# A change to a kernel

A Trainium2 kernel in Tile. Each change is traced through the code before it is run; then its result is given, and at the end why.

## The inputs

From the reference program:

~~~python
D_MODEL = 2048
BATCH = 1
SEQ = 256
DEPTH = 2
HEAD_DIM = 128
MIX_WIDTH = D_MODEL
ATTN_HEADS = (MIX_WIDTH // 2) // HEAD_DIM
ATTN_WIDTH = ATTN_HEADS * HEAD_DIM
GMLP_WIDTH = MIX_WIDTH - ATTN_WIDTH
GMLP_GROUPS = 8
GMLP_GROUP_DIM = GMLP_WIDTH // GMLP_GROUPS
CHUNK = 128
DILATED_BRANCHES = ((128, 1), (512, 4), (2048, 16))
ROPE_THETA = 10000.0
D_FF = 4 * D_MODEL
NORM_EPS = 1e-6
LN_EPS = 1e-5
IN_WIDTH = 3 * ATTN_WIDTH + 2 * GMLP_WIDTH
kernel_name = "hybrid_dilated_attn_gmlp_trunk"
_drawn_inputs = setup_inputs
def setup_inputs(seed: int = 0) -> dict:
    key = jax.random.key(seed)
    ks = jax.random.split(key, 13)
    f32 = jnp.float32
    nrm = lambda k, shape, s: jax.random.normal(k, shape, f32) * s
    return {
        "x": nrm(ks[0], (BATCH, SEQ, D_MODEL), 1.0),
        "norm1_g": 1.0 + nrm(ks[1], (DEPTH, D_MODEL), 0.02),
        "w_in": nrm(ks[2], (DEPTH, D_MODEL, IN_WIDTH), D_MODEL ** -0.5),
        "gmlp_ln_g": 1.0 + nrm(ks[3], (DEPTH, GMLP_GROUPS, GMLP_GROUP_DIM), 0.02),
        "gmlp_ln_b": nrm(ks[4], (DEPTH, GMLP_GROUPS, GMLP_GROUP_DIM), 0.02),
        "w_spatial": nrm(ks[5], (DEPTH, GMLP_GROUPS, CHUNK, CHUNK), CHUNK ** -0.5),
        "b_spatial": 1.0 + nrm(ks[6], (DEPTH, GMLP_GROUPS, CHUNK), 0.1),
        "w_out": nrm(ks[7], (DEPTH, MIX_WIDTH, D_MODEL), MIX_WIDTH ** -0.5),
        "norm2_g": 1.0 + nrm(ks[8], (DEPTH, D_MODEL), 0.02),
        "w_up": nrm(ks[9], (DEPTH, D_MODEL, D_FF), D_MODEL ** -0.5),
        "w_down": nrm(ks[10], (DEPTH, D_FF, D_MODEL), D_FF ** -0.5),
        "final_g": 1.0 + nrm(ks[11], (D_MODEL,), 0.02),
    }
def setup_inputs(seed=0):
    import zlib
    import numpy as np
    out = dict(_drawn_inputs(seed))
    spreads = {}
    factors = {'norm1_g': 3.218, 'gmlp_ln_g': 7.991, 'gmlp_ln_b': 8.0, 'final_g': 8.41, 'norm2_g': 8.0}
    for name, (base, spread) in spreads.items():
        noise = np.random.default_rng([zlib.crc32(name.encode()), seed]).standard_normal(out[name].shape)
        drawn = base * np.exp(spread * noise) if base else spread * noise
        out[name] = __import__('jax').numpy.asarray(drawn.astype(out[name].dtype))
    for name, factor in factors.items():
        out[name] = (out[name] * factor).astype(out[name].dtype)
    return out
~~~

## The kernel

This version passes the check below.

~~~python
import math
from contextlib import ExitStack
import concourse.bass as bass
import concourse.tile as tile
from concourse import mybir
from concourse._compat import with_exitstack
F32 = mybir.dt.float32
F32R = mybir.dt.float32r
I32 = mybir.dt.int32
AF = mybir.ActivationFunctionType
OP = mybir.AluOpType
AX = mybir.AxisListType
P = 128
D = 2048
S = 256
DEPTH = 2
KC = D // P
NH = 8
AW = NH * P
INW = 5 * AW
DFF = 4 * D
NORM_EPS = 1e-6
LN_EPS = 1e-5
SCALE = P ** -0.5
GC0 = math.sqrt(2.0 / math.pi)
GC1 = GC0 * 0.044715
MAGIC = float(0x5F3759DF)
BRANCHES = ((128, 1), (512, 4), (2048, 16))
NEG = -1.0e30
RAW_BUFS = 4
SUB_BUFS = 7
AHEAD = 5
BUDGET = 1.2
def constants():
    import numpy as np
    half = P // 2
    inv = (10000.0 ** (-np.arange(half, dtype=np.float64) / half)).astype(np.float32)
    ang = (np.arange(S, dtype=np.float32)[:, None] * inv[None, :]).astype(np.float64)
    cos, sin = np.cos(ang).T, np.sin(ang).T
    cos = np.concatenate([cos, cos], 0)
    sin = np.concatenate([-sin, sin], 0)
    d = P + np.arange(P)[:, None] - np.arange(2 * P)[None, :]
    n = np.zeros(d.shape)
    for window, dilation in BRANCHES:
        n += (d >= 0) & (d <= window) & (d % dilation == 0)
    mask = np.where(n > 0, np.log(np.maximum(n, 1)), NEG)
    tri = np.triu(np.ones((P, P)))
    return np.concatenate([cos, sin, mask, tri, np.eye(P)], 1).astype(np.float32)
@with_exitstack
def trunk(ctx: ExitStack, tc: tile.TileContext, layout, xT, consts, gains, w, b_sp, w_sp, out):
    nc = tc.nc
    ctx.enter_context(tc.manual_schedule())
    cp = ctx.enter_context(tc.tile_pool(name="cp", bufs=1))
    wp = ctx.enter_context(tc.tile_pool(name="wp", bufs=1))
    tp = ctx.enter_context(tc.tile_pool(name="tp", bufs=1))
    pacc = ctx.enter_context(tc.tile_pool(name="pacc", bufs=2, space=bass.MemoryType.PSUM))
    paux = ctx.enter_context(tc.tile_pool(name="paux", bufs=4, space=bass.MemoryType.PSUM))
    vec, act, pe = nc.vector, nc.scalar, nc.tensor
    def t32(name, shape, bufs=1, tag=None):
        return tp.tile([P, *shape], F32, name=name, tag=tag or name, bufs=bufs)
    def acc_banks():
        return pacc.tile([P, 2, 512], F32, name="acc", tag="acc")
    def aux_bank():
        return paux.tile([P, 512], F32, name="aux", tag="aux")
    class Sub:
        def __init__(self, *spec):
            self.i = len(layout)
            self.kc, self.n = spec[-2:]
            layout.append(spec)
        def load(self, parts):
            self.raw = wp.tile([P, 1024], F32, name="raw", tag="raw", bufs=RAW_BUFS)
            m = 1024 // parts
            for j in range(parts):
                nc.sync.dma_start(self.raw[:, j * m:(j + 1) * m], w[self.i][:, j * m:(j + 1) * m])
        def split(self, parts):
            hi = wp.tile([P, 1024], F32R, name="hi", tag="hi", bufs=SUB_BUFS)
            lo = wp.tile([P, 1024], F32R, name="lo", tag="lo", bufs=SUB_BUFS)
            m = 1024 // parts
            for j in range(parts):
                r = slice(j * m, (j + 1) * m)
                act.activation(hi[:, r], self.raw[:, r], AF.Copy)
                vec.tensor_tensor(lo[:, r], self.raw[:, r], hi[:, r].bitcast(F32), op=OP.subtract)
            self.hi = hi.rearrange("p (k n) -> p k n", n=self.n)
            self.lo = lo.rearrange("p (k n) -> p k n", n=self.n)
    con = cp.tile([P, 1024], F32, name="con")
    cols = cp.tile([P, (2 * DEPTH + 1) * KC + 2 * DEPTH * NH], F32, name="cols")
    g_all = cols[:, 0:(2 * DEPTH + 1) * KC].rearrange("p (a b) -> p a b", b=KC)
    lnb = cols[:, (2 * DEPTH + 1) * KC:].rearrange("p (a b c) -> p a b c", a=DEPTH, b=2)
    cos, sin = con[:, 0:256], con[:, 256:512]
    mask, tri, ident = con[:, 512:768], con[:, 768:896], con[:, 896:1024]
    ones = cp.tile([P, P], F32, name="ones")
    x = cp.tile([P, KC, S], F32, name="x")
    hs = cp.tile([P, KC, 2, S], F32R, name="hs")
    queue, due = [], []
    now = [0]
    def later(delay, cost, fn):
        queue.append((now[0] + delay, cost, fn))
    def soon(delay, fn):
        due.append((now[0] + delay, fn))
    def run_queue(budget):
        for item in [i for i in due if i[0] <= now[0]]:
            due.remove(item)
            item[1]()
        while queue and queue[0][0] <= now[0] and budget > 0:
            _, cost, fn = queue.pop(0)
            budget -= cost
            fn()
    def run_until(done):
        while not done():
            queue.pop(0)[2]()
    def flush():
        while due:
            due.pop(0)[1]()
        run_until(lambda: not queue)
    class Norm:
        def __init__(self, g):
            self.g = g
            self.acc = []
        def chunks(self, c, n=2):
            for j in range(c, c + n):
                act.activation(hs[:, j, 0, :], x[:, j, :], AF.Copy, scale=g_all[:, self.g, j:j + 1])
                vec.scalar_tensor_tensor(hs[:, j, 1, :], x[:, j, :], g_all[:, self.g, j:j + 1],
                                         hs[:, j, 0, :].bitcast(F32), op0=OP.mult, op1=OP.subtract)
        def square(self, c, alone=False):
            sq = t32("nsq", [2, S], tag="cross", bufs=2) if self.acc else t32("nacc", [2, S])
            act.activation(sq, x[:, c:c + 2, :], AF.Square)
            if not self.acc or alone:
                self.acc.append(sq)
            else:
                vec.tensor_tensor(self.acc[0], self.acc[0], sq, op=OP.add)
        def factor(self):
            ps = aux_bank()
            for tt in range(2):
                n = 0
                for a in self.acc:
                    for j in range(2):
                        n += 1
                        pe.matmul(ps[:, tt:tt + 1], lhsT=a[:, j, tt * P:(tt + 1) * P], rhs=ones[:, 0:1],
                                  start=(tt == 0 and n == 1), stop=(n == 2 * len(self.acc)), skip_group_check=True)
            self.r = t32("nr", [2])
            rsqrt(vec, self.r, ps[:, 0:2], 1.0 / D, NORM_EPS, [2])
            self.diag = t32("ndiag", [2, P])
            for tt in range(2):
                vec.tensor_scalar(self.diag[:, tt, :], ident, self.r[:, tt:tt + 1], None, op0=OP.mult)
        def spread(self, copy=True):
            self.ps = aux_bank()
            pe.matmul(self.ps[:, 0:S], lhsT=ones, rhs=self.diag.rearrange("p a b -> p (a b)"), start=True, stop=True)
            if not copy:
                return
            self.R = t32("nR", [S])
            act.activation(self.R, self.ps[:, 0:S], AF.Copy)
    def rsqrt(e, y, src, scale, eps, shape):
        tag = "x".join(map(str, shape))
        v = t32("rv", shape, tag=f"rv{tag}")
        t = t32("rt", shape, tag=f"rt{tag}")
        vec.tensor_scalar(v, src, scale, eps, op0=OP.mult, op1=OP.add)
        vec.tensor_scalar(t.bitcast(I32), v.bitcast(I32), 1, None, op0=OP.logical_shift_right)
        e.tensor_scalar(y.bitcast(I32), t.bitcast(I32), -1.0, MAGIC, op0=OP.mult, op1=OP.add)
        for _ in range(3):
            e.tensor_tensor(t, y, y, op=OP.mult)
            e.tensor_tensor(t, t, v, op=OP.mult)
            e.tensor_scalar(t, t, -0.5, 1.5, op0=OP.mult, op1=OP.add)
            e.tensor_tensor(y, y, t, op=OP.mult)
    steps = []
    def transposed(name, l, row0, nk, col0, ncols, moving, after, between=None):
        order = [(c, k) for c in range(0, ncols, 256) for k in range(0, nk, 4)]
        if between:
            h = nk // 8
            order[h:2 * h], order[2 * h:3 * h] = order[2 * h:3 * h], order[h:2 * h]
        accs = {}
        for n, (c, k0) in enumerate(order):
            if between and n == nk // 4:
                mark(between)
            wt = Sub(name, l, row0 + k0 * P, col0 + c, 4, 256)
            def mm(wt=wt, k0=k0, c=c):
                if k0 == 0:
                    accs[c] = acc_banks()
                for cb in range(2):
                    ps = accs[c][:, cb, :]
                    for k in range(4):
                        xs = moving(k0 + k)
                        pe.matmul(ps, lhsT=wt.hi[:, k, cb * P:(cb + 1) * P], rhs=xs.rearrange("p a b -> p (a b)"),
                                  start=(k0 + k == 0), stop=False, skip_group_check=True)
                        pe.matmul(ps[:, S:], lhsT=wt.lo[:, k, cb * P:(cb + 1) * P], rhs=xs[:, 0, :],
                                  start=False, stop=(k0 + k == nk - 1), skip_group_check=True)
            steps.append((wt, mm, (lambda c=c: after(c, accs[c])) if k0 + 4 == nk else None))
    def natural(name, l, col0, ncols, after):
        for c in range(0, ncols, 512):
            acc = [None]
            for k0 in range(0, KC, 2):
                wt = Sub(name, l, k0 * P, col0 + c, 2, 512)
                def mm(wt=wt, k0=k0, acc=acc):
                    if k0 == 0:
                        acc[0] = acc_banks()
                    for k in range(2):
                        for tt in range(2):
                            xh = hs[:, k0 + k, 0, tt * P:(tt + 1) * P]
                            xl = hs[:, k0 + k, 1, tt * P:(tt + 1) * P]
                            hi, lo = wt.hi[:, k, :], wt.lo[:, k, :]
                            ps = acc[0][:, tt, :]
                            pe.matmul(ps, lhsT=xh, rhs=hi, start=(k0 + k == 0), stop=False)
                            pe.matmul(ps, lhsT=xh, rhs=lo, start=False, stop=False)
                            pe.matmul(ps, lhsT=xl, rhs=hi, start=False, stop=(k0 + k == KC - 1))
                steps.append((wt, mm, (lambda c=c, acc=acc: after(c, acc[0])) if k0 + 2 == KC else None))
    def mark(fn):
        steps.append((None, fn, None))
    def from_hs(k):
        return hs[:, k, :, :]
    def from_tiles(tiles, n):
        return lambda k: tiles[k // n][0][:, k % n, :, :]
    def new_half(cell):
        cell[0] = tp.tile([P, NH, 2, S], F32R, name="half", tag="half", bufs=2)
    def gelu(z, u, then):
        act.activation(u, z, AF.Square)
        def inner():
            vec.scalar_tensor_tensor(u, u, GC0 / (4 * GC1), z, op0=OP.add, op1=OP.mult)
            act.activation(u, u, AF.Tanh, scale=8 * GC1)
            soon(1, outer)
        def outer():
            then(u, z)
        soon(1, inner)
    def joined(z, ps, scale=1.0):
        cross = t32("cross", [2, S], bufs=2)
        act.activation(cross, ps[:, :, S:], AF.Copy, scale=scale)
        if scale == 1.0:
            vec.tensor_tensor(z, cross, ps[:, :, 0:S], op=OP.add)
        else:
            vec.scalar_tensor_tensor(z, ps[:, :, 0:S], scale, cross, op0=OP.mult, op1=OP.add)
    def update(norm, c, ps, final, last):
        vec.tensor_tensor(x[:, c:c + 2, :], x[:, c:c + 2, :], ps[:, :, 0:S], op=OP.add)
        vec.tensor_tensor(x[:, c:c + 2, :], x[:, c:c + 2, :], ps[:, :, S:], op=OP.add)
        if final:
            if not last:
                norm.chunks(c)
            norm.square(c, last and c == KC - 2)
    def layer(l, n1, n2, n3, last):
        par = {}
        def start():
            sb = t32("spb", [NH, P])
            nc.scalar.dma_start(sb, bass.AP(tensor=b_sp.tensor, offset=b_sp.offset + l * AW,
                                            ap=[[0, P], [P, NH], [1, P]]))
            ws = tp.tile([P, NH, P], F32, name="wsp", tag="wsp", bufs=1)
            nc.scalar.dma_start(ws, w_sp[l])
            par["spb"], par["wsp"] = sb, ws
            nc.gpsimd.tensor_tensor(ws, ws, tri[:, None, :].to_broadcast([P, NH, P]), op=OP.mult)
            par["vt"] = t32("vt", [2, AW])
            par["heads"] = par["normed"] = 0
        def shift():
            for i in range(2):
                ps = aux_bank()
                pe.matmul(ps, lhsT=ones, rhs=par["wsp"][:, 4 * i:4 * i + 4, :].rearrange("p a b -> p (a b)"),
                          start=True, stop=True)
                for g in range(4 * i, 4 * i + 4):
                    sb = par["spb"][:, g, :]
                    vec.scalar_tensor_tensor(sb, ps[:, (g - 4 * i) * P:(g - 4 * i + 1) * P], lnb[:, l, 1, g:g + 1], sb,
                                             op0=OP.mult, op1=OP.add)
        mark(start)
        mix_a, mix_g = [None], [None]
        qk = {}
        def after_v(c, ps):
            for tt in range(2):
                act.activation(par["vt"][:, tt, c:c + 512], ps[:, tt, :], AF.Copy, scale=n1.r[:, tt:tt + 1])
        def rope():
            n1.spread()
            n1.cos, n1.sin = t32("cosR", [S]), t32("sinR", [S])
            vec.tensor_tensor(n1.cos, cos, n1.ps[:, 0:S], op=OP.mult)
            vec.tensor_tensor(n1.sin, sin, n1.ps[:, 0:S], op=OP.mult)
            n1.half = t32("nhalf", [2])
            vec.tensor_scalar(n1.half, n1.r, 0.5, None, op0=OP.mult)
        def after_qk(name, j, ps):
            o = t32(name, [2, S], bufs=2)
            joined(o, ps)
            sw = t32("sw", [2, S], bufs=1, tag="tmpA")
            h = P // 2
            act.activation(sw[0:h], o[h:P], AF.Copy)
            act.activation(sw[h:P], o[0:h], AF.Copy)
            vec.tensor_tensor(o, o, n1.cos[:, None, :].to_broadcast([P, 2, S]), op=OP.mult)
            vec.tensor_tensor(sw, sw, n1.sin[:, None, :].to_broadcast([P, 2, S]), op=OP.mult)
            vec.tensor_tensor(o, o, sw, op=OP.add)
            qk[name] = o
            if name == "q":
                q, k = qk["q"], qk["k"]
                later(2, 3.0, lambda: scores(j, q, k))
        def scores(j, q, k):
            s1, s0 = aux_bank(), aux_bank()
            for h in range(2):
                pe.matmul(s1[:, h * S:(h + 1) * S], lhsT=q[:, h, P:S], rhs=k[:, h, :], start=(h == 0), stop=True,
                          skip_group_check=True)
            for h in range(2):
                pe.matmul(s0[:, h * P:(h + 1) * P], lhsT=q[:, h, 0:P], rhs=k[:, h, 0:P], start=(h == 0), stop=True,
                          skip_group_check=True)
            p1, p0 = t32("p1", [2, S], bufs=1), t32("p0", [2, P], bufs=1)
            m = t32("mx", [2, 2])
            den = t32("den", [2, 2])
            for n, (s, p, w) in enumerate(((s1, p1, S), (s0, p0, P))):
                vec.scalar_tensor_tensor(p, s[:, 0:2 * w].rearrange("p (a b) -> p a b", a=2), SCALE,
                                         mask[:, None, 2 * P - w:].to_broadcast([P, 2, w]), op0=OP.mult, op1=OP.add)
                vec.tensor_reduce(m[:, n, :], p, axis=AX.X, op=OP.max, negate=True)
                for h in range(2):
                    act.activation(p[:, h, :], p[:, h, :], AF.Exp, bias=m[:, n, h:h + 1],
                                   accum_out=den[:, n, h:h + 1])
            later(1, 1.5, lambda: normalise(j, p1, p0, den))
        def normalise(j, p1, p0, den):
            vec.reciprocal(den, den)
            for n, p in enumerate((p1, p0)):
                for h in range(2):
                    act.activation(p[:, h, :], p[:, h, :], AF.Copy, scale=den[:, n, h:h + 1])
            later(1, 0.5, lambda: turn(j, p1, p0))
        def turn(j, p1, p0):
            pts = []
            for h in range(2):
                ps = aux_bank()
                for n, src in enumerate((p0[:, h, :], p1[:, h, 0:P], p1[:, h, P:S])):
                    pe.transpose(ps[:, n * P:(n + 1) * P], src, ident)
                pt = t32("pt", [3 * P], bufs=2)
                act.activation(pt, ps[:, 0:3 * P], AF.Copy)
                pts.append(pt)
            later(1, 1.0, lambda: values(j, pts))
        def values(j, pts):
            ps = aux_bank()
            vt = par["vt"]
            for h in range(2):
                c = (2 * j + h) * P
                pe.matmul(ps[:, h * S:(h + 1) * S], lhsT=vt[:, 0, c:c + P], rhs=pts[h][:, 0:S], start=(h == 0),
                          stop=False, skip_group_check=True)
                pe.matmul(ps[:, h * S + P:(h + 1) * S], lhsT=vt[:, 1, c:c + P], rhs=pts[h][:, S:3 * P], start=False,
                          stop=True, skip_group_check=True)
            if mix_a[0] is None:
                new_half(mix_a)
            to_half(mix_a[0], 2 * j, ps.rearrange("p (a b) -> p a b", a=2))
            par["heads"] += 1
        def to_half(t, c, src):
            act.activation(t[:, c:c + 2, 0, :], src, AF.Copy)
            vec.tensor_tensor(t[:, c:c + 2, 1, :], src, t[:, c:c + 2, 0, :].bitcast(F32), op=OP.subtract)
        def after_gv(c, ps):
            z, u = t32("gz", [2, 512], tag="tmpB"), t32("gu", [2, 512], tag="tmpA")
            for tt in range(2):
                act.activation(z[:, tt, :], ps[:, tt, :], AF.Copy, scale=n1.half[:, tt:tt + 1])
            def then(u, z):
                run_until(lambda: par["heads"] == 4)
                if c == 0:
                    par["y"] = t32("gy", [2, AW], tag="vt")
                    par["mv"] = t32("mv", [2, NH, 2])
                vec.scalar_tensor_tensor(par["y"][:, :, c:c + 512], u, 1.0, z, op0=OP.add, op1=OP.mult)
                later(1, 1.5, lambda: stats(c // P))
            gelu(z, u, then)
        def stats(g0):
            y, mv = par["y"], par["mv"]
            st = t32("bst", [2, 4, 6])
            for tt in range(2):
                for g in range(4):
                    vec.bn_stats(st[:, tt, g, :], y[:, tt, (g0 + g) * P:(g0 + g + 1) * P])
            for tt in range(2):
                for g in range(4):
                    vec.bn_aggr(mv[:, tt, g0 + g, :], st[:, tt, g, :])
            later(0, 1.0, lambda: layer_norm(g0))
        def layer_norm(g0):
            y, mv = par["y"], par["mv"]
            r = t32("lr", [2, 4])
            rsqrt(nc.gpsimd, r, mv[:, :, g0:g0 + 4, 1], 1.0, LN_EPS, [2, 4])
            for g in range(4):
                for tt in range(2):
                    yg = y[:, tt, (g0 + g) * P:(g0 + g + 1) * P]
                    nc.gpsimd.tensor_scalar(yg, yg, mv[:, tt, g0 + g, 0:1], r[:, tt, g:g + 1],
                                            op0=OP.subtract, op1=OP.mult)
            par["normed"] += 4
        def spatial(g0):
            run_until(lambda: par["normed"] > g0)
            ps = aux_bank()
            for h in range(2):
                for c in range(2):
                    pe.matmul(ps[:, (2 * h + c) * P:(2 * h + c + 1) * P],
                              lhsT=par["y"][:, c, (g0 + h) * P:(g0 + h + 1) * P],
                              rhs=par["wsp"][:, g0 + h, :], start=(h == 0 and c == 0), stop=True, skip_group_check=True)
            return ps
        def after_gu(c, ps):
            z, u = t32("uz", [2, S], tag="tmpB"), t32("ug", [2, S], tag="tmpA")
            joined(z, ps, 0.5)
            vec.tensor_tensor(z, z, n1.R[:, None, :].to_broadcast([P, 2, S]), op=OP.mult)
            def then(u, z):
                ps = spatial(c // P)
                vec.scalar_tensor_tensor(u, u, 1.0, z, op0=OP.add, op1=OP.mult)
                soon(1, lambda: gate(c // P, u, ps))
            gelu(z, u, then)
        def gate(g0, u, ps):
            sp = t32("sp", [2, S], tag="cross", bufs=2)
            for h in range(2):
                g = g0 + h
                vec.scalar_tensor_tensor(sp[:, h, :].rearrange("p (a b) -> p a b", a=2),
                                         ps[:, h * S:(h + 1) * S].rearrange("p (a b) -> p a b", a=2),
                                         lnb[:, l, 0, g:g + 1],
                                         par["spb"][:, g, None, :].to_broadcast([P, 2, P]),
                                         op0=OP.mult, op1=OP.add)
            vec.tensor_tensor(u, u, sp, op=OP.mult)
            if mix_g[0] is None:
                new_half(mix_g)
            to_half(mix_g[0], g0, u)
        base = len(steps)
        natural("w_in", l, 2 * AW, AW, after_v)
        if l == 0:
            for i in range(KC // 4):
                hook(base + 2 + i, lambda i=i: (n1.square(4 * i), n1.square(4 * i + 2)))
        hook(base + 6, n1.factor)
        hook(base + 8, rope)
        hook(base + 10, shift)
        for j in range(4):
            transposed("w_in", l, 0, KC, AW + j * 256, 256, from_hs, lambda c, ps, j=j: after_qk("k", j, ps))
            transposed("w_in", l, 0, KC, j * 256, 256, from_hs, lambda c, ps, j=j: after_qk("q", j, ps))
        natural("w_in", l, 4 * AW, AW, after_gv)
        transposed("w_in", l, 0, KC, 3 * AW, AW, from_hs, after_gu)
        both = from_tiles([mix_a, mix_g], NH)
        transposed("w_out", l, 0, KC, 0, D, both, lambda c, ps: update(n2, c // P, ps, True, False), between=flush)
        hid = [[None] for _ in range(8)]
        def after_up(e):
            def f(c, ps):
                if hid[e][0] is None:
                    new_half(hid[e])
                z = t32("mz", [2, S], tag="tmpA")
                joined(z, ps)
                vec.tensor_tensor(z, z, n2.R[:, None, :].to_broadcast([P, 2, S]), op=OP.mult)
                vec.scalar_tensor_tensor(z, z, 0.0, z, op0=OP.max, op1=OP.mult)
                to_half(hid[e][0], c // P, z)
            return f
        base = len(steps)
        for e in range(9):
            if e < 8:
                transposed("w_up", l, 0, KC, e * 1024, 1024, from_hs, after_up(e))
            if e:
                transposed("w_down", l, (e - 1) * 1024, 8, 0, D, from_tiles([hid[e - 1]], NH),
                           lambda c, ps, e=e: update(n3, c // P, ps, e == 8, last))
        hook(base + 1, n2.factor)
        hook(base + 2, n2.spread)
    hooks = {}
    def hook(i, fn):
        hooks.setdefault(i, []).append(fn)
    norms = [Norm(i) for i in range(2 * DEPTH + 1)]
    for l in range(DEPTH):
        layer(l, norms[2 * l], norms[2 * l + 1], norms[2 * l + 2], l == DEPTH - 1)
    subs = [wt for wt, _, _ in steps if wt is not None]
    loaded, split = [0], [0]
    def load_to(n, parts=1):
        while loaded[0] < min(n, len(subs)):
            subs[loaded[0]].load(parts)
            loaded[0] += 1
    def split_to(n, parts=1):
        while split[0] < min(n, len(subs)):
            subs[split[0]].split(parts)
            split[0] += 1
            load_to(split[0] + RAW_BUFS)
    xv = xT.rearrange("(k p) t -> p k t", p=P)
    def load_x(c, n):
        nc.sync.dma_start(x[:, c:c + n, :], xv[:, c:c + n, :])
    nc.scalar.dma_start(cols, gains)
    load_x(0, 2)
    load_to(1, 2)
    for c in range(2, 8, 2):
        load_x(c, 2)
        load_to(1 + c // 2)
    nc.scalar.dma_start(con, consts)
    vec.memset(ones, 1.0)
    for c in range(0, KC, 2):
        norms[0].chunks(c, 2)
        if c < 4:
            split_to(c // 2 + 1, 2)
        elif c < 10:
            split_to(c // 2 + 1)
        if 2 <= c < 10:
            load_x(c + 6, 2)
    done = 0
    for n, (wt, mm, after) in enumerate(steps):
        now[0] = done
        if wt is None:
            mm()
        else:
            split_to(done + 1 + AHEAD)
            mm()
            done += 1
            if after is not None:
                after()
        for fn in hooks.get(n, []):
            fn()
        run_queue(BUDGET)
    flush()
    n = norms[-1]
    n.factor()
    n.spread(copy=False)
    ov = out.rearrange("(k p) t -> p k t", p=P)
    for c in range(KC):
        vec.scalar_tensor_tensor(x[:, c, :], x[:, c, :], g_all[:, n.g, c:c + 1], n.ps[:, 0:S], op0=OP.mult, op1=OP.mult)
        if c % 2:
            nc.sync.dma_start(ov[:, c - 1:c + 1, :], x[:, c - 1:c + 1, :])
def kernel(x, norm1_g, w_in, gmlp_ln_g, gmlp_ln_b, w_spatial, b_spatial, w_out, norm2_g, w_up, w_down, final_g):
    import numpy as np
    import concourse.bacc as bacc
    from concourse.bass_utils import run_bass_kernel_spmd
    a = {k: np.asarray(v) for k, v in locals().items() if k not in ("np", "bacc", "run_bass_kernel_spmd")}
    gains = np.stack([v for l in range(DEPTH) for v in (a["norm1_g"][l], a["norm2_g"][l])] + [a["final_g"]])
    norm = np.stack([a["gmlp_ln_g"], a["gmlp_ln_b"]], 1)
    arrays = {
        "xT": a["x"][0].T,
        "consts": constants(),
        "gains": np.concatenate([gains.reshape(-1, P).T, norm.reshape(-1, P).T], 1),
        "b_sp": a["b_spatial"],
        "w_sp": a["w_spatial"].transpose(0, 3, 1, 2),
    }
    arrays = {f"in_{k}": np.ascontiguousarray(v) for k, v in arrays.items()}
    nc = bacc.Bacc("TRN2", target_bir_lowering=False, num_devices=1)
    def dram(k, shape, kind="ExternalInput"):
        return nc.dram_tensor(k, shape, F32, kind=kind).ap()
    ap = {k: dram(k, v.shape) for k, v in arrays.items()}
    count = sum(a[k].size for k in ("w_in", "w_out", "w_up", "w_down")) // (P * 1024)
    layout = []
    with tile.TileContext(nc) as tc:
        trunk(tc, layout, ap["in_xT"], ap["in_consts"], ap["in_gains"], dram("in_w", (count, P, 1024)),
              ap["in_b_sp"], ap["in_w_sp"], dram("out", (D, S), "ExternalOutput"))
    w = np.empty((count, P, 1024), np.float32)
    for i, (k, l, r0, c0, kc, n) in enumerate(layout):
        w[i].reshape(P, kc, n)[:] = a[k][l, r0:r0 + kc * P, c0:c0 + n].reshape(kc, P, n).transpose(1, 0, 2)
    arrays["in_w"] = w
    r = run_bass_kernel_spmd(nc, [arrays], core_ids=[0])
    return np.ascontiguousarray(r.results[0]["out"].T)[None]
~~~

## The check

Each version is built for the chip and then run in the instruction-level simulator with its race detector on. The run must end, and the outputs must be finite and agree with the reference within bounds. A version can fail by a data race, a semaphore race, a deadlock, NaN or inf, wrong values, a read of memory that it has not written, or a refusal by the build. The simulator fills memory that was never written with NaN and refuses most reads of bytes that still belong to an earlier tile. Tile gives a tile its slot at its first write; tiles of one tag take their slots in the order in which the code first writes them, while other ready work may be reordered; a deadlock over slots is found when the kernel is built. The race detector takes semaphore waits and drains, with what follows from them, as order. Queue order serves between TensorE's matmuls and transposes, except in the row-tile case below; on another engine it does not order a compute instruction's write after an earlier compute instruction's read, whatever the distance. It also counts as data races, when nothing orders them, two engines on one PSUM bank and 32-partition quadrant, reads included; two matmuls from different row tiles of one tiling mode into one bank and quadrant; and two Pool instructions in which different Q7 cores both read or both write the same 16 partitions, the cores being counted from each operand's start partition. A wait on an engine's compute instruction covers its earlier compute instructions. Most reads of SBUF or PSUM bytes last written under another tensor's name are refused, padding included.

## Change 1, to the kernel above

~~~diff
--- before.py
+++ after.py
@@ -28,8 +28,8 @@
 BRANCHES = ((128, 1), (512, 4), (2048, 16))
 NEG = -1.0e30
 RAW_BUFS = 4
-SUB_BUFS = 7
-AHEAD = 5
+HI_BUFS = 8
+LO_BUFS = 7
 BUDGET = 1.2
 def constants():
     import numpy as np
@@ -72,16 +72,19 @@
             m = 1024 // parts
             for j in range(parts):
                 nc.sync.dma_start(self.raw[:, j * m:(j + 1) * m], w[self.i][:, j * m:(j + 1) * m])
-        def split(self, parts):
-            hi = wp.tile([P, 1024], F32R, name="hi", tag="hi", bufs=SUB_BUFS)
-            lo = wp.tile([P, 1024], F32R, name="lo", tag="lo", bufs=SUB_BUFS)
+        def high(self, parts):
+            self.h = wp.tile([P, 1024], F32R, name="hi", tag="hi", bufs=HI_BUFS)
+            self.hi = self.h.rearrange("p (k n) -> p k n", n=self.n)
+            m = 1024 // parts
+            for j in range(parts):
+                act.activation(self.h[:, j * m:(j + 1) * m], self.raw[:, j * m:(j + 1) * m], AF.Copy)
+        def low(self, parts):
+            lo = wp.tile([P, 1024], F32R, name="lo", tag="lo", bufs=LO_BUFS)
+            self.lo = lo.rearrange("p (k n) -> p k n", n=self.n)
             m = 1024 // parts
             for j in range(parts):
                 r = slice(j * m, (j + 1) * m)
-                act.activation(hi[:, r], self.raw[:, r], AF.Copy)
-                vec.tensor_tensor(lo[:, r], self.raw[:, r], hi[:, r].bitcast(F32), op=OP.subtract)
-            self.hi = hi.rearrange("p (k n) -> p k n", n=self.n)
-            self.lo = lo.rearrange("p (k n) -> p k n", n=self.n)
+                vec.tensor_tensor(lo[:, r], self.raw[:, r], self.h[:, r].bitcast(F32), op=OP.subtract)
     con = cp.tile([P, 1024], F32, name="con")
     cols = cp.tile([P, (2 * DEPTH + 1) * KC + 2 * DEPTH * NH], F32, name="cols")
     g_all = cols[:, 0:(2 * DEPTH + 1) * KC].rearrange("p (a b) -> p a b", b=KC)
@@ -97,10 +100,11 @@
         queue.append((now[0] + delay, cost, fn))
     def soon(delay, fn):
         due.append((now[0] + delay, fn))
-    def run_queue(budget):
+    def run_due():
         for item in [i for i in due if i[0] <= now[0]]:
             due.remove(item)
             item[1]()
+    def run_queue(budget):
         while queue and queue[0][0] <= now[0] and budget > 0:
             _, cost, fn = queue.pop(0)
             budget -= cost
@@ -236,6 +240,8 @@
     def layer(l, n1, n2, n3, last):
         par = {}
         def start():
+            if l == 0:
+                nc.scalar.dma_start(con, consts)
             sb = t32("spb", [NH, P])
             nc.scalar.dma_start(sb, bass.AP(tensor=b_sp.tensor, offset=b_sp.offset + l * AW,
                                             ap=[[0, P], [P, NH], [1, P]]))
@@ -254,10 +260,16 @@
                     sb = par["spb"][:, g, :]
                     vec.scalar_tensor_tensor(sb, ps[:, (g - 4 * i) * P:(g - 4 * i + 1) * P], lnb[:, l, 1, g:g + 1], sb,
                                              op0=OP.mult, op1=OP.add)
-        mark(start)
+        if l:
+            mark(start)
         mix_a, mix_g = [None], [None]
         qk = {}
         def after_v(c, ps):
+            if l == 0 and c == 0:
+                soon(5, lambda: values_in(c, ps))
+            else:
+                values_in(c, ps)
+        def values_in(c, ps):
             for tt in range(2):
                 act.activation(par["vt"][:, tt, c:c + 512], ps[:, tt, :], AF.Copy, scale=n1.r[:, tt:tt + 1])
         def rope():
@@ -268,7 +280,7 @@
             n1.half = t32("nhalf", [2])
             vec.tensor_scalar(n1.half, n1.r, 0.5, None, op0=OP.mult)
         def after_qk(name, j, ps):
-            o = t32(name, [2, S], bufs=2)
+            o = t32(name, [2, S], bufs=2 if name == "k" else 1)
             joined(o, ps)
             sw = t32("sw", [2, S], bufs=1, tag="tmpA")
             h = P // 2
@@ -397,12 +409,15 @@
             to_half(mix_g[0], g0, u)
         base = len(steps)
         natural("w_in", l, 2 * AW, AW, after_v)
+        d = 0
         if l == 0:
+            d = 7
             for i in range(KC // 4):
-                hook(base + 2 + i, lambda i=i: (n1.square(4 * i), n1.square(4 * i + 2)))
-        hook(base + 6, n1.factor)
-        hook(base + 8, rope)
-        hook(base + 10, shift)
+                hook(base + 6 + i, lambda i=i: (n1.square(4 * i), n1.square(4 * i + 2)))
+            hook(base + 4, start)
+        hook(base + d + 3, n1.factor)
+        hook(base + d + 6, rope)
+        hook(base + d + 8, shift)
         for j in range(4):
             transposed("w_in", l, 0, KC, AW + j * 256, 256, from_hs, lambda c, ps, j=j: after_qk("k", j, ps))
             transposed("w_in", l, 0, KC, j * 256, 256, from_hs, lambda c, ps, j=j: after_qk("q", j, ps))
@@ -437,42 +452,47 @@
     for l in range(DEPTH):
         layer(l, norms[2 * l], norms[2 * l + 1], norms[2 * l + 2], l == DEPTH - 1)
     subs = [wt for wt, _, _ in steps if wt is not None]
-    loaded, split = [0], [0]
+    n_load, n_high, n_low = [0], [0], [0]
     def load_to(n, parts=1):
-        while loaded[0] < min(n, len(subs)):
-            subs[loaded[0]].load(parts)
-            loaded[0] += 1
-    def split_to(n, parts=1):
-        while split[0] < min(n, len(subs)):
-            subs[split[0]].split(parts)
-            split[0] += 1
-            load_to(split[0] + RAW_BUFS)
+        while n_load[0] < min(n, len(subs)):
+            subs[n_load[0]].load(parts)
+            n_load[0] += 1
+    def high_to(n, parts=1):
+        while n_high[0] < min(n, len(subs)):
+            subs[n_high[0]].high(parts)
+            n_high[0] += 1
+    def low_to(n, parts=1):
+        while n_low[0] < min(n, len(subs)):
+            subs[n_low[0]].low(parts)
+            n_low[0] += 1
     xv = xT.rearrange("(k p) t -> p k t", p=P)
-    def load_x(c, n):
-        nc.sync.dma_start(x[:, c:c + n, :], xv[:, c:c + n, :])
+    def load_x(c):
+        if c < KC:
+            nc.sync.dma_start(x[:, c:c + 2, :], xv[:, c:c + 2, :])
     nc.scalar.dma_start(cols, gains)
-    load_x(0, 2)
-    load_to(1, 2)
-    for c in range(2, 8, 2):
-        load_x(c, 2)
-        load_to(1 + c // 2)
-    nc.scalar.dma_start(con, consts)
     vec.memset(ones, 1.0)
-    for c in range(0, KC, 2):
-        norms[0].chunks(c, 2)
-        if c < 4:
-            split_to(c // 2 + 1, 2)
-        elif c < 10:
-            split_to(c // 2 + 1)
-        if 2 <= c < 10:
-            load_x(c + 6, 2)
+    for i in range(RAW_BUFS):
+        load_x(2 * i)
+        load_to(i + 1, 2 if i == 0 else 1)
+    for i in range(2):
+        norms[0].chunks(2 * i)
+        high_to(i + 1, 2 - i)
+        low_to(i + 1, 2 - i)
     done = 0
     for n, (wt, mm, after) in enumerate(steps):
         now[0] = done
         if wt is None:
             mm()
         else:
-            split_to(done + 1 + AHEAD)
+            ahead = LO_BUFS - 2 if done > 12 else min(2 + done // 2, LO_BUFS - 2)
+            if done + 2 < KC // 2:
+                norms[0].chunks(2 * done + 4)
+            high_to(done + 2 + ahead)
+            run_due()
+            low_to(done + 1 + ahead)
+            if n_load[0] < n_low[0] + RAW_BUFS:
+                load_x(2 * n_load[0])
+                load_to(n_low[0] + RAW_BUFS)
             mm()
             done += 1
             if after is not None:
~~~

### Trace

1. Hunks in the diff's order.
 - Constants: `SUB_BUFS`/`AHEAD` give way to `HI_BUFS = 8` and `LO_BUFS = 7`; this touches tags hi and lo.
 - `Sub`: `split` becomes `high` (ScalarE copy into `self.h`) and `low` (VectorE subtract).
 - `run_due` is separated from `run_queue`.
 - `start` loads `con` when `l == 0`; `mark(start)` remains only for `l` = 1.
 - `after_v` defers `values_in` by 5 for layer 0, column 0.
 - Tag q goes from 2 slots to 1.
 - Hooks move: start at 4, squares at 6 to 9, factor at 10, rope at 13, shift at 15 for layer 0; 3, 6, 8 past base for layer 1.
 - Counters become `n_load`, `n_high`, `n_low`; `low` no longer triggers a load. `load_x` moves two chunks per call, and a bound drops c >= 16.
 - Prologue: four x loads, four weight loads, two chunk pairs, two splits.
 - Main loop: chunks, high, due work, low, then x and weight loads.

2. SBUF space: tag hi grows by 4096 bytes and tag q shrinks by 2048. In bytes per partition, cp is 4096 + 448 + 512 + 16384 + 32768 = 54208. wp is 16384 + 32768 + 28672 = 77824.
 tp: cross 4096, nacc 2048, ndiag 1024, nR 1024, spb 4096, wsp 4096, vt 8192, cosR and sinR 2048, k 4096, q 2048, tmpA 4096, p1 and p0 3072, pt 3072, half 32768 and tmpB 4096 make 79872. Small tiles padded to 32 bytes add about 608.
 The total is 212512 against about 208 KiB = 212992, the usable size that the Trainium skill's SBUF page gives. It fits by a few hundred bytes if padding is that small.

3. hi slots: at step `done`, `high_to(done + 2 + 5)` reaches index done + 6 while `mm` uses index done. Live indices are done to done + 6, which is 7 of 8 slots. `low_to(done + 6)` reaches done + 5, so 6 of 7 lo slots. Each new write reuses a slot whose matmuls are already emitted. No slot cycle appears here.

4. Is `n1.r` written before the deferred `values_in`? Layer 0 has no initial mark, so base = 0 and step n has `done` = n. `after_v(0)` runs at step 7 with now = 7 and becomes due at 12. `hook(base + d + 3, n1.factor)` is step 10. `run_due()` at step 12 follows it, and `par["vt"]` exists from step 4. The acc slot is wanted again at step 16, after its readers at step 12. This closes.

5. Is `con` loaded before use? `start` at step 4 writes it. `tri` is read in `start` after the DMA, `ident` in factor at step 10, and `cos` at step 13. All read the same tile after its write in program order. This closes.

6. Does one q slot suffice? `o = t32(name, ...)` for the next q comes 8 steps after the previous one. `later(2, 3.0, ...)` emits `scores` for the old q long before that, since the queue runs at least one eligible item a step. This closes.

7. Due work now runs before `mm`. For `after_gu` at step s, inner falls at s + 1, outer at s + 2 and gate at s + 3; the next `after_gu` is at s + 4, so tmpA and tmpB are free. The last group ends by the third w_out step, before the flush after four. This closes.

8. Does every chunk of x get loaded? The prologue runs `load_x(2 * i)` for i = 0 to 3, giving c = 0, 2, 4, 6, so chunks 0 to 7. `load_to(i + 1)` leaves `n_load` = 4. The second loop runs `high_to` and `low_to` to 2, so `n_low` = 2. Neither one loads now.

9. Main loop, step 0. `ahead` = min(2 + 0, 5) = 2. `norms[0].chunks(4)` reads chunks 4 and 5, which are loaded. `high_to(4)` uses raw 2 and 3, loaded. `low_to(3)` sets `n_low` = 3. The test `n_load[0] < n_low[0] + RAW_BUFS` is 4 < 7. `load_x(2 * n_load[0])` is `load_x(8)`, covering chunks 8 and 9. `load_to(7)` then loads weights 4, 5 and 6 in one call, so `n_load` jumps from 4 to 7.

10. Step 1. `ahead` = 2 + 1 // 2 = 2. `chunks(6)` is loaded. `high_to(5)` runs and `low_to(4)` sets `n_low` = 4. The test is 7 < 8, and the call is `load_x(14)`, chunks 14 and 15. `load_to(8)` makes `n_load` = 8. Values 5 and 6 of the counter were never seen by `load_x`, so c = 10 and c = 12 were not issued.

11. Step 2. `ahead` = 3, `chunks(8)` is loaded, `high_to(7)` runs, and `low_to(6)` sets `n_low` = 6. The test 8 < 10 holds, but `load_x(16)` fails `if c < KC` and issues nothing. `n_load` becomes 10 and only grows. Does another line load chunks 10 to 13? The only DMA into `x` is inside `load_x`, and its only calls are the prologue's and this one. The other writers of `x` are `update` and the final scaling, both far later. Nothing closes the suspicion.

12. Step 3. `done + 2 < KC // 2` is 5 < 8, so `norms[0].chunks(10)` runs `act.activation(hs[:, j, 0, :], x[:, j, :], AF.Copy, ...)` for j = 10 and 11. Those bytes of `x` have never been written under any name. Tile `x` owns its slot since its first DMA, and it is the only tile of its tag in cp, the first pool opened, so no earlier tile's data lies there. Step 4's `chunks(12)` repeats it for j = 12 and 13. The squares at steps 8 and 9 read the same bytes.

13. Is a middle trip also wrong? At done = 13, `ahead` = 5 and `low_to(19)` allows loads up to 23, with `high_to(20)` using raw indices up to 19. The weight ring is consistent: at most 4 raws lie beyond the lows. At done = 12, `ahead` = min(8, 5) = 5, so there is no discontinuity. The last trips are bounded by `len(subs)`.

14. Weighing. Space, slots, hooks and deferred evacuation close. Chunks 10 to 13 of `x` are never loaded, because `n_load` advances by three in step 0 while `load_x` issues one pair per trip. This holds on every schedule. The first thing met is the ScalarE copy in `chunks(10)` reading unwritten SBUF. If that read is not itself reported, the NaN fill spreads through `hs` into every matmul sum and would show as NaN. The forecast is a read of never-written memory, with NaN the nearest alternative.

Verdict before the run: it reads memory that it has not written, or goes out of bounds (chance of passing: 3 in 100).

### Result

The version read memory that it had not written, or went out of bounds.

~~~text
RuntimeError: Attempt to read data for sbuf tensor x_75 (id: 9) accessed memory that's uninitialized
~~~

## Trying a fix

Steps 9 to 12 found this: `x_75` in the message is tile `x`, whose chunks 10 to 13 no DMA fills before `chunks(10)` reads them. The message names no chunk. A repair can issue one `load_x` per weight load; the prologue already does.

~~~diff
--- before.py
+++ after.py
@@ -491,7 +491,7 @@
             run_due()
             low_to(done + 1 + ahead)
-            if n_load[0] < n_low[0] + RAW_BUFS:
+            while n_load[0] < min(n_low[0] + RAW_BUFS, len(subs)):
                 load_x(2 * n_load[0])
-                load_to(n_low[0] + RAW_BUFS)
+                load_to(n_load[0] + 1)
             mm()
             done += 1
~~~

Step 0 now issues `load_x` at 8, 10 and 12, and step 1 at 14, so every pair precedes its `chunks` call. The bound by `len(subs)` ends the loop on the last trips. Weight counts stay as before, so no ring is deeper. The build already accepted the space. What remains is a fault that the first hid, in the moved hooks, the deferred `values_in` or the single q slot; those orders recount cleanly, so a pass is likely. Chance of passing: 88 in 100.

The patched version passed the check.

The pass bears the patch out. One `load_x` per weight load is one way to repair it, not the only one: each pair only has to be loaded before its `chunks` call. The patched version was not run on a chip. It cures the fault, since the missing data is now loaded, adds no order beyond need and keeps the re-paced loads, hooks and slots.

## Why change 1 failed

The check refuses most reads of bytes that nothing has written, the ScalarE copy in `chunks(10)` among them, and such a read is one of the ways to fail listed with the check itself. Before the change, the prologue gave each pair of chunks its own `load_x`, at fixed values of `c` that no weight counter could skip. A chip would be harmed too, by the code (not run): leftover SBUF bytes would stand in for a quarter of the input.

The trace in hindsight. Steps 8 to 12 decided it and hold: the counter traced value by value, the search for another writer of `x`, and the placing of the first read at done = 3.

The space total in step 2 recounts to 212512 bytes, below about 208 KiB. The padding was hedged there; the build produced a program that ran, so the doubt whether it fits is settled. The NaN alternative in step 14 did not come first.

To carry over. When loads are re-paced from a fixed loop to a shared counter, list each value the counter takes at the call and check that every chunk is issued, above all where a catch-up `while` can move the counter by more than one between calls.
